# A change to a kernel

A Trainium2 kernel in Tile. Each change is traced through the code before it is run; then its result is given, and at the end why.

## The inputs

From the reference program:

~~~python
D_MODEL = 1024
BATCH = 1
SEQ = 512
DEPTH = 2
HEAD_DIM = 64
GRID_W = 64
Q_BLOCK = 128
EPS = 1e-6
NEG_BIG = -1e30
F_MIN = 1e-6
A_HEADS = 6
A_KV_HEADS = 2
ROPE_THETA = 10000.0
B_HEADS = 4
B_KEY_DIM = 64
B_CHUNK = 64
C_HEADS = 6
C_KV_HEADS = 2
C_BRANCHES = ((128, 1), (512, 4), (2048, 16))
D_FF = 2816
CONV_W = 3
A_W = A_HEADS * HEAD_DIM
B_W = B_HEADS * HEAD_DIM
B_K = B_HEADS * B_KEY_DIM
C_W = C_HEADS * HEAD_DIM
MIX_W = A_W + B_W + C_W
SPLITS = (A_W, A_KV_HEADS * HEAD_DIM, A_KV_HEADS * HEAD_DIM,
          B_K, B_K, B_K, B_W, B_W,
          C_W, C_KV_HEADS * HEAD_DIM, C_KV_HEADS * HEAD_DIM)
IN_W = sum(SPLITS)
kernel_name = "hybrid_parallel_rope_hgrn2_dilated_encoder"
_drawn_inputs = setup_inputs
def setup_inputs(seed: int = 0) -> dict:
    key = jax.random.key(seed)
    ks = jax.random.split(key, 20)
    nrm = lambda k, shape, s: jax.random.normal(k, shape, jnp.float32) * s
    return {
        "x": nrm(ks[0], (BATCH, SEQ, D_MODEL), 1.0),
        "c": nrm(ks[1], (BATCH, D_MODEL), 1.0),
        "w_ada": nrm(ks[2], (DEPTH, D_MODEL, 6 * D_MODEL), D_MODEL ** -0.5),
        "b_ada": nrm(ks[3], (DEPTH, 6 * D_MODEL), 0.01),
        "norm_g": 1.0 + nrm(ks[4], (DEPTH, 2, D_MODEL), 0.01),
        "w_in": nrm(ks[5], (DEPTH, D_MODEL, IN_W), D_MODEL ** -0.5),
        "a_q_norm": 1.0 + nrm(ks[6], (DEPTH, HEAD_DIM), 0.01),
        "a_k_norm": 1.0 + nrm(ks[7], (DEPTH, HEAD_DIM), 0.01),
        "b_lb": nrm(ks[8], (2, DEPTH, B_K), 0.5),
        "b_out_norm": 1.0 + nrm(ks[9], (DEPTH, HEAD_DIM), 0.01),
        "c_q_norm": 1.0 + nrm(ks[10], (DEPTH, HEAD_DIM), 0.01),
        "c_k_norm": 1.0 + nrm(ks[11], (DEPTH, HEAD_DIM), 0.01),
        "w_out": nrm(ks[12], (DEPTH, MIX_W, D_MODEL), MIX_W ** -0.5),
        "w_up": nrm(ks[13], (DEPTH, D_MODEL, 2 * D_FF), D_MODEL ** -0.5),
        "conv_w": nrm(ks[14], (DEPTH, CONV_W, 2 * D_FF), CONV_W ** -0.5),
        "conv_b": nrm(ks[15], (DEPTH, 2 * D_FF), 0.01),
        "w_down": nrm(ks[16], (DEPTH, D_FF, D_MODEL), D_FF ** -0.5),
    }
def setup_inputs(seed=0):
    import zlib
    import numpy as np
    out = dict(_drawn_inputs(seed))
    spreads = {}
    factors = {'norm_g': 4.774,
     'a_q_norm': 8.0,
     'a_k_norm': 8.0,
     'b_out_norm': 8.0,
     'c_q_norm': 8.0,
     'c_k_norm': 8.0,
     'conv_b': 7.222}
    for name, (base, spread) in spreads.items():
        noise = np.random.default_rng([zlib.crc32(name.encode()), seed]).standard_normal(out[name].shape)
        drawn = base * np.exp(spread * noise) if base else spread * noise
        out[name] = __import__('jax').numpy.asarray(drawn.astype(out[name].dtype))
    for name, factor in factors.items():
        out[name] = (out[name] * factor).astype(out[name].dtype)
    return out
~~~

## The kernel

This version passes the check below. Parts that the changes do not touch are left out, as marked.

~~~python
from contextlib import ExitStack
import numpy as np
import concourse.bass as bass
import concourse.tile as tile
from concourse import mybir
from concourse.masks import make_identity
from concourse._compat import with_exitstack
F32 = mybir.dt.float32
F32R = mybir.dt.float32r
BF16 = mybir.dt.bfloat16
U8 = mybir.dt.uint8
AF = mybir.ActivationFunctionType
ALU = mybir.AluOpType
AX = mybir.AxisListType
PSUM = bass.MemoryType.PSUM
P = 128
L = 2
D = 1024
KT = 8
S = 512
TT = 4
HD = 64
EPS = 1e-6
F_MIN = 1e-6
BIG = 1e30
DFF = 2816
NFF = DFF // P
LEVELS = (128, 64, 32, 16)
BASE = 8
def _cols(a):
    a = a.reshape(a.shape[:-1] + (-1, P))
    return np.moveaxis(a, -1, 0)
def _fm(w, cols):
    k = w.shape[0] // P
    out = np.stack([w[:, c] for c in cols])
    return out.reshape(len(cols), k, P, P).transpose(0, 2, 1, 3).reshape(len(cols), P, k * P)
def _tm(w, cols):
    out = np.stack([w[:, c] for c in cols])
    nb = len(cols)
    return out.reshape(nb, 4, 2, P, 512).transpose(0, 1, 3, 2, 4).reshape(nb, 4, P, 1024)
def _consts():
    half = HD // 2
# ... lines 43 to 55 left out
    mult = (d <= 64).astype(np.int64) + ((d <= 256) & (d % 4 == 0)) + ((d <= 1024) & (d % 16 == 0))
# ... lines 57 to 61 left out
    same = s // BASE == tk // BASE
# ... lines 63 to 72 left out
def _arrange(i):
# ... lines 74 to 97 left out
    o["gains"] = np.stack([np.stack([np.concatenate([np.tile(f[a][l], 6), np.tile(f[b][l], 2)])
                                     for a, b in (("a_q_norm", "a_k_norm"), ("c_q_norm", "c_k_norm"))]) for l in range(L)])
    o["lb"] = f["b_lb"].reshape(2, L, 4, 64).transpose(0, 3, 1, 2).reshape(P, L, 4)
    o["gout"] = np.tile(f["b_out_norm"].T, (2, 1))
    o.update(_consts())
    return {k: np.ascontiguousarray(v) for k, v in o.items()}
def interleave(procs, seq=None, log=None):
    live = {n: [0.0, g, sp] for n, (g, sp) in procs.items()}
    seq = iter(seq or "")
    while live:
        want = next(seq, None)
        names = sorted(live, key=lambda n: (n != want, live[n][0]))
        for n in names:
            e = live[n]
            try:
                c = next(e[1])
            except StopIteration:
                del live[n]
                break
            if c is not None:
                if log is not None:
                    log.append(n)
                e[0] += c / e[2]
                break
        else:
            raise RuntimeError("every process waits")
LOG = [[], []]
K = dict(
    speed=[(1.0, 1.0, 1.0, 0.3), (1.0, 1.0, 1.0, 0.3)],
    order=["a v c f0 q0 f1 g0 f2 q1 f3 g1", "a v c f0 q0 f1 g0 f2 q1 f3 g1"],
    seq=[None, None],
    tq0=["mm mm sc sc"] * 2, tv=["hg hg tp tp"] * 2, tq1=["mm mm hg hg"] * 2,
    side0=[1, 1, 1, 1, 1, 1, 1, 1], lside=3,
    wpri=1000, wpri0=1, xq=(), raw=3, ada=2, pb=4, hd=3, he=4, nx=0,
)
@with_exitstack
def trunk(ctx: ExitStack, tc: tile.TileContext, a, out):
    nc = tc.nc
    V, A, G, T = nc.vector, nc.scalar, nc.gpsimd, nc.tensor
    cp = ctx.enter_context(tc.tile_pool(name="cp", bufs=1))
    wp = ctx.enter_context(tc.tile_pool(name="wp", bufs=2))
    hp = ctx.enter_context(tc.tile_pool(name="hp", bufs=1))
    ps = ctx.enter_context(tc.tile_pool(name="ps", bufs=1, space=PSUM))
    def psum(tag):
        return ps.tile([P, 512], F32, tag=tag, bufs=2, name="ps_" + tag)
    def const(name, shape, src, eng=nc.scalar):
        t = cp.tile(shape, F32, name=name)
        eng.dma_start(out=t, in_=src)
        return t
    csb = const("csb", [P, D], a["c"].broadcast_to([P, D]))
    xs = []
    for k in range(KT):
        t = hp.tile([P, S], F32, tag="x", bufs=8, name="x")
        (nc.scalar if k in K["xq"] else nc.sync).dma_start(out=t, in_=a["x"][k])
        xs.append(t)
    b_ada = const("b_ada", [P, L, 48], a["b_ada"], nc.sync)
    norm_g = const("norm_g", [P, L, 2, KT], a["norm_g"], nc.sync)
    last_silu = A.activation(out=csb, in_=csb, func=AF.Silu)
    ones = cp.tile([P, P], F32, name="ones")
    G.memset(ones, 1.0)
    epsc = cp.tile([P, 1], F32, name="epsc")
    G.memset(epsc, EPS)
    wpri = [K["wpri0"]]
    def wload(src, n):
        with tc.high_priority(offset=wpri[0]):
            return wload_(src, n)
    def wload_(src, n):
        raw = wp.tile([P, 1024], F32, tag="raw", bufs=K["raw"], name="raw")
        nc.sync.dma_start(out=raw[:, :n], in_=src)
        hi = wp.tile([P, 1024], F32R, tag="whi", bufs=2, name="whi")
        A.copy(out=hi[:, :n], in_=raw[:, :n])
        lo = wp.tile([P, 1024], F32R, tag="wlo", bufs=2, name="wlo")
        V.tensor_tensor(out=lo[:, :n], in0=raw[:, :n], in1=hi[:, :n].bitcast(F32), op=ALU.subtract)
        return hi, lo
    def dense_fm(acc, src, rhs, k0=0, n=None):
        have = len(rhs)
        n = n or have
        for k0 in range(k0, have, 8):
            nk = min(8, have - k0)
            hi, lo = wload(src[:, k0 * P:(k0 + nk) * P], nk * P)
            for k in range(nk):
                sl = slice(k * P, (k + 1) * P)
                rh, rl = rhs[k0 + k]
                first, last = k0 + k == 0, k0 + k == n - 1
                T.matmul(acc, hi[:, sl], rh, start=first, stop=False)
                T.matmul(acc, hi[:, sl], rl, start=False, stop=False)
                T.matmul(acc, lo[:, sl], rh, start=False, stop=last)
            yield 0.65 * nk
    def dense_tm(accs, src, lhs):
        for c in range(4):
            hi, lo = wload(src[c], 1024)
            for k in range(2):
                kt = 2 * c + k
                lh, ll = lhs[kt]
                wh, wl = hi[:, k * 512:(k + 1) * 512], lo[:, k * 512:(k + 1) * 512]
                for t in range(TT):
                    sl = slice(t * P, (t + 1) * P)
                    T.matmul(accs[t], lh[:, sl], wh, start=kt == 0, stop=False)
                    T.matmul(accs[t], ll[:, sl], wh, start=False, stop=False)
                    T.matmul(accs[t], lh[:, sl], wl, start=False, stop=kt == KT - 1)
            yield 5.2
    def split(x, hi, lo):
        A.copy(out=hi, in_=x)
        V.tensor_tensor(out=lo, in0=x, in1=hi.bitcast(F32), op=ALU.subtract)
    modc = [cp.tile([P, 48], F32, name=f"modc{l}") for l in range(L)]
    def ada(l, j, side=False, w=None, after=None):
        if w is None:
            w = wp.tile([P, D], F32, tag="ada", bufs=K["ada"], name="adaw")
        nc.sync.dma_start(out=w, in_=a["w_ada"][l, j])
        col = modc[l][:, j:j + 1]
        if side:
            G.tensor_tensor(out=w, in0=w, in1=csb, op=ALU.mult)
            with tc.issue_after(after.ins) if after else ExitStack():
                A.activation(out=w, in_=w, func=AF.Copy, accum_out=col)
            G.tensor_tensor(out=col, in0=col, in1=b_ada[:, l, j:j + 1], op=ALU.add)
        else:
            V.tensor_tensor_reduce(out=w, in0=w, in1=csb, scale=1.0, scalar=b_ada[:, l, j:j + 1], op0=ALU.mult, op1=ALU.add,
                                   accum_out=col)
    def hpair():
        hi = hp.tile([P, S], F32R, tag="h", bufs=16, name="h_hi")
        lo = hp.tile([P, S], F32R, tag="h", bufs=16, name="h_lo")
        return hi, lo
    def inv_rms(dst, src, n):
        A.activation(out=dst, in_=src, func=AF.Ln, scale=1.0 / n, bias=epsc[:, 0:1])
        return A.activation(out=dst, in_=dst, func=AF.Exp, scale=-0.5)
    class Norm:
        def __init__(self, new, l, which, both=False):
            self.new, self.l, self.w, self.n, self.both = new, l, which, 0, both
            self.ga = cp.tile([P, KT], F32, tag="ga", name="ga")
            self.acc = None
        def total(self, sq, start, stop):
            if self.acc is None:
                self.acc = psum("tp")
            T.matmul(self.acc, ones, sq, start=start, stop=stop)
        def square(self, x):
            sq = self.new("sq", 3)
            if self.n % 2 and self.both:
                V.tensor_tensor(out=sq, in0=x, in1=x, op=ALU.mult)
            else:
                A.activation(out=sq, in_=x, func=AF.Square)
            if self.n == 0:
                self.ssq = sq
            elif self.n < KT - 1:
                V.tensor_tensor(out=sq, in0=self.ssq, in1=sq, op=ALU.add)
                self.ssq = sq
            else:
                self.total(self.ssq, True, False)
                self.total(sq, False, True)
            self.n += 1
        def rms(self, after=None):
            self.rb = self.new("rb", 1)
            if after is None:
                inv_rms(self.rb, self.acc, D)
                return
            with tc.issue_after(after.ins):
                pre = A.preload_act_table_set("natural_log_exp_and_others")
            with tc.issue_after(pre.ins):
                return inv_rms(self.rb, self.acc, D)
        def gains(self, k0, k1):
            sc = modc[self.l][:, 24 * self.w + 8:24 * self.w + 16]
            V.scalar_tensor_tensor(out=self.ga[:, k0:k1], in0=sc[:, k0:k1], scalar=1.0, in1=norm_g[:, self.l, self.w, k0:k1],
                                   op0=ALU.add, op1=ALU.mult)
        def scaled(self, k, z, x):
            G.tensor_scalar(out=z, in0=x, scalar1=self.ga[:, k:k + 1], scalar2=1.0, op0=ALU.mult, op1=ALU.mult)
        def finish(self, k, z):
            sh = modc[self.l][:, 24 * self.w + k:24 * self.w + k + 1]
            hi, lo = hpair()
            self.last = A.activation(out=hi, in_=z, func=AF.Identity, bias=sh)
            V.scalar_tensor_tensor(out=lo, in0=z, scalar=sh, in1=hi.bitcast(F32), op0=ALU.add, op1=ALU.subtract)
            return hi, lo
    def late(name, shape, dt=F32):
        return cp.tile(shape, dt, name=name)
    conv = late("conv", [P, L, NFF, 2, 4])
    rope = late("rope", [P, 2, TT, HD])
    blk = late("blk", [P, P])
    role = late("role", [P, 2])
# ... lines 274 to 277 left out
    rst = late("rst", [P, S], BF16)
    masks = late("masks", [P, 6, TT, P], U8)
    lbe, lb, lbc, sm = (late(n, [P, L, 4]) for n in ("lbe", "lb", "lbc", "sm"))
    lbm, lbs, cum = (late(n, [P, 4]) for n in ("lbm", "lbs", "cum"))
    def constants(mf, rf, after):
        mf = mf[:, 0:6 * P].rearrange("p (n s) -> p n s", s=P)
        with tc.issue_after(after.ins):
# ... lines 285 to 287 left out
        V.tensor_copy(out=rst, in_=rf)
        V.tensor_copy(out=masks, in_=mf.unsqueeze(2).broadcast_to([P, 6, TT, P]))
        V.tensor_tensor(out=lbm, in0=lbr[:, 0], in1=lbr[:, 1], op=ALU.max)
        for l in range(L):
            V.tensor_tensor(out=lbe[:, l], in0=lbr[:, l], in1=lbm, op=ALU.subtract)
        A.activation(out=lbe, in_=lbe, func=AF.Exp)
        V.tensor_tensor(out=lbs, in0=lbe[:, 0], in1=lbe[:, 1], op=ALU.add)
        V.reciprocal(out=lbs, in_=lbs)
        V.tensor_tensor(out=sm, in0=lbe, in1=lbs.unsqueeze(1).broadcast_to([P, L, 4]), op=ALU.mult)
        V.tensor_copy(out=cum, in_=sm[:, 0])
        V.tensor_tensor(out=lb[:, 0], in0=cum, in1=sm[:, 0], op=ALU.subtract)
# ... lines 299 to 301 left out
        V.tensor_scalar(out=lbc, in0=lb, scalar1=-1.0, scalar2=1.0, op0=ALU.mult, op1=ALU.add)
    hs = []
    for l in range(L):
        xd = a["x"] if l == 0 else xdram
        with tc.tile_pool(name=f"mix{l}", bufs=1) as mp:
            vst = mp.tile([P, TT, 4, 2, HD], F32R, name="vst")
            bi = mp.tile([P, TT, 4, HD], F32, name="bi")
            sgs, fs, qs, done = {}, {}, {}, set()
            os_ = []
            def w(tag, bufs=1, dt=F32, n=512):
                return mp.tile([P, n], dt, tag=tag, bufs=bufs, name=tag)
            def need(*keys):
                while not all(k in done for k in keys):
                    yield None
            def sigmoid(dst, src):
                A.activation(out=dst, in_=src, func=AF.Exp, scale=-1.0)
                A.activation(out=dst, in_=dst, func=AF.Ln, bias=1.0)
                A.activation(out=dst, in_=dst, func=AF.Exp, scale=-1.0)
            tags = dict(sq=("p", K["pb"]), rb=("hqq", 1))
            nm_ = Norm(lambda tag, bufs: w(*tags[tag]), 0, 0, both=True) if l == 0 else None
            def first():
                nm = nm_
                for k in range(KT):
                    nm.square(xs[k])
                rms = nm.rms(last_silu)
                os_.extend(hp.tile([P, S], F32, tag="x", bufs=8, name="o") for _ in range(KT))
                room = []
                for k in range(2 * KT):
                    r = k % 6
                    room.append(None if r < 2 else mp.tile([P, D], F32, tag=("pth", "ptl")[r % 2], bufs=2, name="adaw"))
                for k in range(KT):
                    ada(0, 8 + k, w=room[2 * k])
                    ada(0, k, side=K["side0"][k], w=room[2 * k + 1], after=rms)
                    nm.gains(k, k + 1)
                    z = w("hE", K["he"])
                    V.scalar_tensor_tensor(out=z, in0=xs[k], scalar=nm.ga[:, k:k + 1], in1=nm.rb, op0=ALU.mult, op1=ALU.mult)
                    hs.append(nm.finish(k, z))
                    yield
            def proj_f(h):
                acc = psum("mm")
                yield from dense_fm(acc, a["w_inf"][l, h], hs)
                f = w("hf", 2)
                sigmoid(f, acc)
                V.tensor_scalar(out=f, in0=f, scalar1=lbc[:, l, h:h + 1], scalar2=lb[:, l, h:h + 1], op0=ALU.mult, op1=ALU.add)
                V.tensor_scalar(out=f, in0=f, scalar1=F_MIN, scalar2=None, op0=ALU.max)
                fs[h] = f
                done.add(f"f{h}")
            def proj_q(i):
                acc = psum("mm")
                yield from dense_fm(acc, a["w_inf"][l, 4 + i], hs)
                for j in range(2):
                    q = w("hq", 2)
                    A.copy(out=q[0:64], in_=acc[64 * j:64 * j + 64])
                    A.copy(out=q[64:128], in_=acc[64 * j:64 * j + 64])
                    qs[2 * i + j] = q
                done.add(f"q{i}")
            def proj_g(i):
                acc = psum("mm")
                yield from dense_fm(acc, a["w_inf"][l, 6 + i], hs)
                sg = w("sg", 2)
                sigmoid(sg, acc)
                V.scalar_tensor_tensor(out=sg, in0=sg, scalar=gout[:, l:l + 1], in1=acc, op0=ALU.mult, op1=ALU.mult)
                sgs[i] = sg
                done.add(f"g{i}")
            def proj_v():
                accs = [psum(g) for g in K['tv'][l].split()]
                yield from dense_tm(accs, a["w_int"][l, 0], hs)
                for t in range(TT):
                    src = accs[t][:, 0:256].rearrange("p (h d) -> p h d", d=HD)
                    A.copy(out=vst[:, t, :, 0, :], in_=src)
                    V.tensor_tensor(out=vst[:, t, :, 1, :], in0=src, in1=vst[:, t, :, 0, :].bitcast(F32), op=ALU.subtract)
                    A.copy(out=bi[:, t], in_=accs[t][:, 256:512].rearrange("p (h d) -> p h d", d=HD))
                done.add("v")
            def proj_qk(m, xgs):
                accs = [psum(g) for g in (K['tq0'], K['tq1'])[m][l].split()]
                yield from dense_tm(accs, a["w_int"][l, 1 + m], hs)
                gq = w("gq")
                nc.scalar.dma_start(out=gq, in_=a["gains"][l, m:m + 1, :].broadcast_to([P, 512]))
                G.tensor_scalar(out=gq[:, 0:384], in0=gq[:, 0:384], scalar1=(0.125, -0.125)[m], scalar2=1.0,
                                op0=ALU.mult, op1=ALU.mult)
                v3 = lambda z: z.rearrange("p (h d) -> p h d", d=HD)
                v5 = lambda z: z.rearrange("p (h g s d) -> p h g s d", g=2, s=2, d=16)
                sss, mine = [], []
                for t in range(TT):
                    acc = accs[t]
                    xg = os_[5 * m + t] if t < 3 else w("qxg")
                    V.tensor_tensor(out=xg, in0=acc, in1=gq, op=ALU.mult)
                    sq = w("p", K['pb'])
                    A.activation(out=sq, in_=acc, func=AF.Square)
                    ss = mp.tile([P, 8], F32, tag="qss", bufs=4, name="qss")
                    V.tensor_reduce(out=ss, in_=v3(sq), axis=AX.X, op=ALU.add)
                    sss.append(ss)
                    mine.append(xg)
                    yield 0.5
                for t in range(TT):
                    ss, xg = sss[t], mine[t]
                    rs = mp.tile([P, 3, 8], F32, tag="qrs", bufs=2, name="qrs")
                    r_, v_, u_ = rs[:, 0], rs[:, 1], rs[:, 2]
                    inv_rms(r_, ss, HD)
                    V.tensor_scalar(out=v_, in0=ss, scalar1=1.0 / HD, scalar2=EPS, op0=ALU.mult, op1=ALU.add)
                    V.tensor_tensor(out=u_, in0=r_, in1=r_, op=ALU.mult)
                    V.tensor_tensor(out=u_, in0=u_, in1=v_, op=ALU.mult)
                    V.tensor_scalar(out=u_, in0=u_, scalar1=-0.5, scalar2=1.5, op0=ALU.mult, op1=ALU.add)
                    V.tensor_tensor(out=r_, in0=r_, in1=u_, op=ALU.mult)
                    if m == 0:
                        t1 = w("p", K['pb'])
                        t2 = w("p", K['pb'])
                        G.tensor_tensor(out=v3(t1), in0=v3(xg), in1=rope[:, 0, t].unsqueeze(1).broadcast_to([P, 8, HD]), op=ALU.mult)
                        sn = rope[:, 1, t].rearrange("p (g s d) -> p g s d", s=2, d=16)
                        for g in range(2):
                            G.tensor_tensor(out=v5(t2)[:, :, g], in0=v5(xg)[:, :, g, ::-1, :],
                                            in1=sn[:, g].unsqueeze(1).broadcast_to([P, 8, 2, 16]), op=ALU.mult)
                        V.tensor_tensor(out=xg, in0=t1, in1=t2, op=ALU.add)
                    V.tensor_tensor(out=v3(xg), in0=v3(xg), in1=r_.unsqueeze(2).broadcast_to([P, 8, HD]), op=ALU.mult)
                    xgs.append(xg)
                    yield 0.5
                done.add(f"qk{m}")
            def stack(g, xgs, stacks):
                grp = mp.tile([P, 5, S], F32R, tag="qkT", bufs=2, name="qkT")
                stacks[g] = grp
                for t in range(TT):
                    xg = xgs[t]
                    qv = xg[:, 192 * g:192 * g + 192].rearrange("p (h d) -> p h d", d=HD)
                    kv = xg[:, 384 + 64 * g:448 + 64 * g]
                    kb = kv.unsqueeze(1).broadcast_to([P, 2, HD])
                    st = mp.tile([P, 5, 2, HD], F32R, tag="qkst", bufs=2, name="qkst")
                    A.copy(out=st[:, 0:3, 0], in_=qv)
                    V.tensor_tensor(out=st[:, 0:3, 1], in0=qv, in1=st[:, 0:3, 0].bitcast(F32), op=ALU.subtract)
                    A.copy(out=st[:, 3], in_=kb)
                    V.tensor_tensor(out=st[:, 4], in0=kb, in1=st[:, 3].bitcast(F32), op=ALU.subtract)
                    sl = slice(t * P, (t + 1) * P)
                    fl = lambda n: st[:, n].rearrange("p c d -> p (c d)").bitcast(F32)
                    tp = psum("tp")
                    for n in range(4):
                        T.transpose(tp[:, n * P:(n + 1) * P], fl(n), ident)
                    A.copy(out=grp[:, 0:4, sl], in_=tp.rearrange("p (n q) -> p n q", q=P))
                    tp = psum("tp")
                    T.transpose(tp[:, 0:P], fl(4), ident)
                    A.copy(out=grp[:, 4, sl], in_=tp[:, 0:P])
                    yield 1.5
            def attend(m, h, stacks):
# ... lines 443 to 448 left out
                for t in range(TT):
                    sl = slice(t * P, (t + 1) * P)
                    if t % 2 == 0:
                        pth = mp.tile([P, TT, 2 * P], F32R, tag="pth", bufs=2, name="pth")
                        ptl = mp.tile([P, TT, 2 * P], F32R, tag="ptl", bufs=2, name="ptl")
# ... lines 454 to 456 left out
                    mx = mp.tile([P, 4], F32, tag="mx", bufs=4, name="mx")
# ... lines 458 to 483 left out
                tmp = mp.tile([64, S], F32, tag="p", bufs=K['pb'], name="avt")
# ... lines 485 to 488 left out
            def hgrn(h):
# ... lines 490 to 550 left out
                dc = mp.tile([P, 4], F32, tag="hdc", bufs=1, name="hdc")
# ... lines 552 to 568 left out
                st = mp.tile([P, TT, HD], F32, tag="hst", bufs=1, name="hst")
# ... lines 570 to 589 left out
            def hgrn_out(i):
                o = os_[3 + i]
                sq = w("hE", K['he'])
                A.activation(out=sq, in_=o, func=AF.Square)
                acc = psum("hg")
                T.matmul(acc, blk, sq, start=True, stop=True)
                inv_rms(sq, acc, HD)
                V.tensor_tensor(out=sq, in0=sq, in1=sgs[i], op=ALU.mult)
                V.tensor_tensor(out=o, in0=o, in1=sq, op=ALU.mult)
                yield 3.0
            def b_side():
                for i in range(2):
                    yield from need(f"q{i}")
                    for j in range(2):
                        yield from need(f"f{2 * i + j}")
                        yield from hgrn(2 * i + j)
                    yield from need(f"g{i}")
                    yield from hgrn_out(i)
                done.add("b")
            xgA, xgC, stA, stC = [], [], {}, {}
            def a_side():
                yield from need("qk0")
                yield from stack(0, xgA, stA)
                yield from stack(1, xgA, stA)
                yield from need("v")
                for h in range(3):
                    yield from attend(0, h, stA)
                yield from need("qk1")
                yield from stack(0, xgC, stC)
                for h in range(3, 6):
                    yield from attend(0, h, stA)
                done.add("a")
                yield from stack(1, xgC, stC)
                for h in range(6):
                    yield from attend(1, h, stC)
            ms, waccs = [], []
            def dense():
                jobs = dict(f0=proj_f(0), f1=proj_f(1), f2=proj_f(2), f3=proj_f(3), q0=proj_q(0), q1=proj_q(1), g0=proj_g(0),
                            g1=proj_g(1), v=proj_v(), a=proj_qk(0, xgA), c=proj_qk(1, xgC))
                order = K['order'][l].split()
                if l == 0:
                    nf = first()
                    head = [jobs[n] for n in order[:2]]
                    for c in range(4):
                        next(nf)
                        next(nf)
                        if c == 1:
                            constants(w("tab", 2, n=896), w("hkT"), nm_.last)
                        for g in head:
                            yield next(g)
                    wpri[0] = K["wpri"]
                for n in order:
                    g = jobs[n]
                    yield from g
                yield from need("a", "b")
                for k in range(5):
                    ms.append(hpair())
                    split(os_[k], *ms[k])
                for f in range(4):
                    acc = psum(("mm", "hg")[f // 2])
                    waccs.append(acc)
                    yield from dense_fm(acc, a["w_out"][l, f], ms, n=8)
            def late_ada():
                if l == 0:
                    yield from need("v")
                    for n, j in enumerate(list(range(16, 24)) + list(range(32, 40)) + list(range(24, 32))):
                        ada(0, j, side=K["lside"] and n % K["lside"] == 1)
                        yield 1.2
            if l > 0:
                os_.extend(hp.tile([P, S], F32, tag="x", bufs=8, name="o") for _ in range(KT))
            sp = K["speed"][l]
            interleave(dict(d=(dense(), sp[0]), b=(b_side(), sp[1]), a=(a_side(), sp[2]), m=(late_ada(), sp[3])), K["seq"][l], LOG[l])
            for k in range(5, KT):
                ms.append(hpair())
                split(os_[k], *ms[k])
        with tc.tile_pool(name=f"nrmb{l}", bufs=1) as np_:
            new = lambda tag, bufs: np_.tile([P, S], F32, tag=tag, bufs=bufs, name=tag)
            nm = Norm(new, l, 1)
            nm.gains(0, KT)
            xs, zs = [], []
            for k in range(KT):
                t = hp.tile([P, S], F32, tag="x", bufs=8, name="x")
                nc.scalar.dma_start(out=t, in_=xd[k])
                if k < 4:
                    acc = waccs[k]
                    for _ in dense_fm(acc, a["w_out"][l, k], ms, k0=5, n=8):
                        pass
                else:
                    acc = psum(("mm", "sc")[k // 2 % 2])
                    for _ in dense_fm(acc, a["w_out"][l, k], ms):
                        pass
                V.scalar_tensor_tensor(out=t, in0=acc, scalar=modc[l][:, 16 + k:17 + k], in1=t, op0=ALU.mult, op1=ALU.add)
                xs.append(t)
                nm.square(t)
                zs.append(new("xg", KT))
                nm.scaled(k, zs[k], t)
            nm.rms()
            hs = []
            for k in range(KT):
                V.tensor_tensor(out=zs[k], in0=zs[k], in1=nm.rb, op=ALU.mult)
                hs.append(nm.finish(k, zs[k]))
        adas = []
        if l == 0:
            adas += [(0, j) for j in range(40, 48)]
        if l + 1 < L:
            adas += [(l + 1, j) for j in list(range(8, 16)) + list(range(8)) + list(range(16, 48))]
        total, traced = len(adas), 0
        with tc.tile_pool(name=f"ffn{l}", bufs=1) as fp:
            acts = []
            def conv_u(acc, i, j):
                wv = lambda n: conv[:, l, i, j, n:n + 1]
                u = fp.tile([P, S], F32, tag=f"u{j}", bufs=2, name="u")
                A.activation(out=u, in_=acc, func=AF.Identity, scale=wv(1), bias=wv(3))
                V.scalar_tensor_tensor(out=u[:, 1:S], in0=acc[:, 0:S - 1], scalar=wv(0), in1=u[:, 1:S], op0=ALU.mult, op1=ALU.add)
                V.scalar_tensor_tensor(out=u[:, 0:S - 1], in0=acc[:, 1:S], scalar=wv(2), in1=u[:, 0:S - 1], op0=ALU.mult, op1=ALU.add)
                return u
            for i in range(NFF):
                us = []
                for j in range(2):
                    acc = psum(("mm", "sc")[i % 2])
                    for _ in dense_fm(acc, a["w_up"][l, 2 * i + j], hs):
                        pass
                    us.append(conv_u(acc, i, j))
                last_silu = A.activation(out=us[0], in_=us[0], func=AF.Silu)
                G.tensor_tensor(out=us[0], in0=us[0], in1=us[1], op=ALU.mult)
                hi = fp.tile([P, S], F32R, tag="ahi", bufs=NFF, name="ahi")
                lo = fp.tile([P, S], F32R, tag="alo", bufs=NFF, name="alo")
                split(us[0], hi, lo)
                acts.append((hi, lo))
                while adas and total - len(adas) < total * (i + 1) * 2 / (3 * NFF):
                    ada(*adas.pop(0))
            with tc.tile_pool(name=f"nrma{l}", bufs=1) as np_:
                if l + 1 < L:
                    xdram = nc.dram_tensor(f"xd{l}", (KT, P, S), F32, kind="Internal").ap()
                    new = lambda tag, bufs: np_.tile([P, S], F32, tag=tag, bufs=bufs, name=tag)
                    nm = Norm(new, l + 1, 0)
                    hs, zs = [], []
                for k in range(KT):
                    acc = psum("mm")
                    for _ in dense_fm(acc, a["w_down"][l, k], acts):
                        if adas:
                            ada(*adas.pop(0))
                    V.scalar_tensor_tensor(out=xs[k], in0=acc, scalar=modc[l][:, 40 + k:41 + k], in1=xs[k], op0=ALU.mult, op1=ALU.add)
                    if l == L - 1:
                        nc.scalar.dma_start(out=out[k], in_=xs[k])
                    else:
                        nc.scalar.dma_start(out=xdram[k], in_=xs[k])
                        nm.square(xs[k])
                        if not k:
                            nm.gains(0, KT)
                        zs.append(hp.tile([P, S], F32, tag="h", bufs=16, name="xg"))
                        nm.scaled(k, zs[k], xs[k])
                while adas:
                    ada(*adas.pop(0))
                if l + 1 < L:
                    nm.rms(last_silu)
                    for k in range(KT):
                        z = new("z", 2)
                        V.tensor_tensor(out=z, in0=zs[k], in1=nm.rb, op=ALU.mult)
                        hs.append(nm.finish(k, z))
def build(nc, arrays):
    args = {}
    for name, v in arrays.items():
        args[name] = nc.dram_tensor(f"in_{name}", v.shape, mybir.dt.from_np(v.dtype), kind="ExternalInput").ap()
    out = nc.dram_tensor("out_0", (KT, P, S), F32, kind="ExternalOutput").ap()
    with tile.TileContext(nc) as tc:
        trunk(tc, args, out)
def kernel(**inputs):
    import concourse.bacc as bacc
    from concourse.bass_utils import run_bass_kernel_spmd as run
    nc = bacc.Bacc("TRN2", target_bir_lowering=False, num_devices=1)
    arrays = _arrange(inputs)
    build(nc, arrays)
    r = run(nc, [{f"in_{k}": v for k, v in arrays.items()}], core_ids=[0])
    y = np.asarray(r.results[0]["out_0"])
    return np.ascontiguousarray(y.transpose(2, 0, 1).reshape(1, S, D))
~~~

## The check

Each version is built for the chip and then run in the instruction-level simulator with its race detector on. The run must end, and the outputs must be finite and agree with the reference within bounds. A version can fail by a data race, a semaphore race, a deadlock, NaN or inf, wrong values, a read of memory that it has not written, or a refusal by the build. The simulator fills memory that was never written with NaN and refuses most reads of bytes that still belong to an earlier tile. Tile gives a tile its slot at its first write; tiles of one tag take their slots in the order in which the code first writes them, while other ready work may be reordered; a deadlock over slots is found when the kernel is built. The race detector takes semaphore waits and drains, with what follows from them, as order. Queue order serves between TensorE's matmuls and transposes, except in the row-tile case below; on another engine it does not order a compute instruction's write after an earlier compute instruction's read, whatever the distance. It also counts as data races, when nothing orders them, two engines on one PSUM bank and 32-partition quadrant, reads included; two matmuls from different row tiles of one tiling mode into one bank and quadrant; and two Pool instructions in which different Q7 cores both read or both write the same 16 partitions, the cores being counted from each operand's start partition. A wait on an engine's compute instruction covers its earlier compute instructions. Most reads of SBUF or PSUM bytes last written under another tensor's name are refused, padding included.

## Change 1, to the kernel above

~~~diff
--- before.py
+++ after.py
@@ -27,6 +27,7 @@
 NFF = DFF // P
 LEVELS = (128, 64, 32, 16)
 BASE = 8
+ALL, HALVES = slice(0, S), (slice(0, S // 2), slice(S // 2, S))
 def _cols(a):
     a = a.reshape(a.shape[:-1] + (-1, P))
     return np.moveaxis(a, -1, 0)
@@ -128,7 +129,7 @@
     seq=[None, None],
     tq0=["mm mm sc sc"] * 2, tv=["hg hg tp tp"] * 2, tq1=["mm mm hg hg"] * 2,
     side0=[1, 1, 1, 1, 1, 1, 1, 1], lside=3,
-    wpri=1000, wpri0=1, xq=(), raw=3, ada=2, pb=4, hd=3, he=4, nx=0,
+    wpri=1000, wpri0=1, xq=(), raw=3, ada=2, pb=4, hd=3, he=4, wo=["05 15 25 35"] * 2, wob="mm mm hg hg mm mm sc sc".split(),
 )
 @with_exitstack
 def trunk(ctx: ExitStack, tc: tile.TileContext, a, out):
@@ -158,12 +159,15 @@
     epsc = cp.tile([P, 1], F32, name="epsc")
     G.memset(epsc, EPS)
     wpri = [K["wpri0"]]
+    def wraw(src, n):
+        raw = wp.tile([P, 1024], F32, tag="raw", bufs=K["raw"], name="raw")
+        nc.sync.dma_start(out=raw[:, :n], in_=src)
+        return raw
     def wload(src, n):
         with tc.high_priority(offset=wpri[0]):
             return wload_(src, n)
     def wload_(src, n):
-        raw = wp.tile([P, 1024], F32, tag="raw", bufs=K["raw"], name="raw")
-        nc.sync.dma_start(out=raw[:, :n], in_=src)
+        raw = wraw(src, n)
         hi = wp.tile([P, 1024], F32R, tag="whi", bufs=2, name="whi")
         A.copy(out=hi[:, :n], in_=raw[:, :n])
         lo = wp.tile([P, 1024], F32R, tag="wlo", bufs=2, name="wlo")
@@ -183,18 +187,35 @@
                 T.matmul(acc, hi[:, sl], rl, start=False, stop=False)
                 T.matmul(acc, lo[:, sl], rh, start=False, stop=last)
             yield 0.65 * nk
-    def dense_tm(accs, src, lhs):
-        for c in range(4):
-            hi, lo = wload(src[c], 1024)
+    def dense_half(acc, hi, lo, rhs, k0, n, sl):
+        for k in range(hi.shape[-1] // P):
+            rh, rl = (t[:, sl] for t in rhs[k0 + k])
+            wsl = slice(k * P, (k + 1) * P)
+            T.matmul(acc[:, sl], hi[:, wsl], rh, start=k0 + k == 0, stop=False)
+            T.matmul(acc[:, sl], hi[:, wsl], rl, start=False, stop=False)
+            T.matmul(acc[:, sl], lo[:, wsl], rh, start=False, stop=k0 + k == n - 1)
+    def dense_tm(accs, src, lhs, halves=False):
+        def go(c, hi, lo, ts):
             for k in range(2):
                 kt = 2 * c + k
                 lh, ll = lhs[kt]
                 wh, wl = hi[:, k * 512:(k + 1) * 512], lo[:, k * 512:(k + 1) * 512]
-                for t in range(TT):
+                for t in ts:
                     sl = slice(t * P, (t + 1) * P)
                     T.matmul(accs[t], lh[:, sl], wh, start=kt == 0, stop=False)
                     T.matmul(accs[t], ll[:, sl], wh, start=False, stop=False)
                     T.matmul(accs[t], lh[:, sl], wl, start=False, stop=kt == KT - 1)
+        c0 = 0
+        if halves:
+            ws = [wload(src[c], 1024) for c in range(2)]
+            for ts in ((0, 1), (2, 3)):
+                for c in range(2):
+                    go(c, *ws[c], ts)
+                    yield 2.6
+            c0 = 2
+        for c in range(c0, 4):
+            hi, lo = wload(src[c], 1024)
+            go(c, hi, lo, range(TT))
             yield 5.2
     def split(x, hi, lo):
         A.copy(out=hi, in_=x)
@@ -222,49 +243,47 @@
         return A.activation(out=dst, in_=dst, func=AF.Exp, scale=-0.5)
     class Norm:
         def __init__(self, new, l, which, both=False):
-            self.new, self.l, self.w, self.n, self.both = new, l, which, 0, both
+            self.new, self.l, self.w, self.both = new, l, which, both
             self.ga = cp.tile([P, KT], F32, tag="ga", name="ga")
-            self.acc = None
-        def total(self, sq, start, stop):
+            self.acc, self.rb, self.sq = None, None, []
+        def total(self, sq, sl, start, stop):
             if self.acc is None:
                 self.acc = psum("tp")
-            T.matmul(self.acc, ones, sq, start=start, stop=stop)
-        def square(self, x):
-            sq = self.new("sq", 3)
-            if self.n % 2 and self.both:
-                V.tensor_tensor(out=sq, in0=x, in1=x, op=ALU.mult)
+            T.matmul(self.acc[:, sl], ones, sq[:, sl], start=start, stop=stop)
+        def square(self, k, x, sl=ALL):
+            if len(self.sq) == k:
+                self.sq.append(self.new("sq", 3))
+            sq = self.sq[k]
+            if k % 2 and self.both:
+                V.tensor_tensor(out=sq[:, sl], in0=x[:, sl], in1=x[:, sl], op=ALU.mult)
             else:
-                A.activation(out=sq, in_=x, func=AF.Square)
-            if self.n == 0:
-                self.ssq = sq
-            elif self.n < KT - 1:
-                V.tensor_tensor(out=sq, in0=self.ssq, in1=sq, op=ALU.add)
-                self.ssq = sq
-            else:
-                self.total(self.ssq, True, False)
-                self.total(sq, False, True)
-            self.n += 1
-        def rms(self, after=None):
-            self.rb = self.new("rb", 1)
-            if after is None:
-                inv_rms(self.rb, self.acc, D)
-                return
-            with tc.issue_after(after.ins):
-                pre = A.preload_act_table_set("natural_log_exp_and_others")
-            with tc.issue_after(pre.ins):
-                return inv_rms(self.rb, self.acc, D)
+                A.activation(out=sq[:, sl], in_=x[:, sl], func=AF.Square)
+            if 0 < k < KT - 1:
+                V.tensor_tensor(out=sq[:, sl], in0=self.sq[k - 1][:, sl], in1=sq[:, sl], op=ALU.add)
+            elif k == KT - 1:
+                self.total(self.sq[k - 1], sl, True, False)
+                self.total(sq, sl, False, True)
+        def rms(self, after=None, sl=ALL):
+            if self.rb is None:
+                self.rb = self.new("rb", 1)
+            with ExitStack() as es:
+                if after is not None:
+                    with tc.issue_after(after.ins):
+                        pre = A.preload_act_table_set("natural_log_exp_and_others")
+                    es.enter_context(tc.issue_after(pre.ins))
+                return inv_rms(self.rb[:, sl], self.acc[:, sl], D)
         def gains(self, k0, k1):
             sc = modc[self.l][:, 24 * self.w + 8:24 * self.w + 16]
             V.scalar_tensor_tensor(out=self.ga[:, k0:k1], in0=sc[:, k0:k1], scalar=1.0, in1=norm_g[:, self.l, self.w, k0:k1],
                                    op0=ALU.add, op1=ALU.mult)
         def scaled(self, k, z, x):
             G.tensor_scalar(out=z, in0=x, scalar1=self.ga[:, k:k + 1], scalar2=1.0, op0=ALU.mult, op1=ALU.mult)
-        def finish(self, k, z):
+        def finish(self, k, z, pair, sl=ALL):
             sh = modc[self.l][:, 24 * self.w + k:24 * self.w + k + 1]
-            hi, lo = hpair()
+            hi, lo = (t[:, sl] for t in pair)
+            z = z[:, sl]
             self.last = A.activation(out=hi, in_=z, func=AF.Identity, bias=sh)
             V.scalar_tensor_tensor(out=lo, in0=z, scalar=sh, in1=hi.bitcast(F32), op0=ALU.add, op1=ALU.subtract)
-            return hi, lo
     def late(name, shape, dt=F32):
         return cp.tile(shape, dt, name=name)
     conv = late("conv", [P, L, NFF, 2, 4])
@@ -322,7 +341,7 @@
             def first():
                 nm = nm_
                 for k in range(KT):
-                    nm.square(xs[k])
+                    nm.square(k, xs[k])
                 rms = nm.rms(last_silu)
                 os_.extend(hp.tile([P, S], F32, tag="x", bufs=8, name="o") for _ in range(KT))
                 room = []
@@ -335,7 +354,8 @@
                     nm.gains(k, k + 1)
                     z = w("hE", K["he"])
                     V.scalar_tensor_tensor(out=z, in0=xs[k], scalar=nm.ga[:, k:k + 1], in1=nm.rb, op0=ALU.mult, op1=ALU.mult)
-                    hs.append(nm.finish(k, z))
+                    hs.append(hpair())
+                    nm.finish(k, z, hs[k])
                     yield
             def proj_f(h):
                 acc = psum("mm")
@@ -374,7 +394,7 @@
                 done.add("v")
             def proj_qk(m, xgs):
                 accs = [psum(g) for g in (K['tq0'], K['tq1'])[m][l].split()]
-                yield from dense_tm(accs, a["w_int"][l, 1 + m], hs)
+                yield from dense_tm(accs, a["w_int"][l, 1 + m], hs, l > 0 and m == 0)
                 gq = w("gq")
                 nc.scalar.dma_start(out=gq, in_=a["gains"][l, m:m + 1, :].broadcast_to([P, 512]))
                 G.tensor_scalar(out=gq[:, 0:384], in0=gq[:, 0:384], scalar1=(0.125, -0.125)[m], scalar2=1.0,
@@ -622,7 +642,15 @@
                 yield from stack(1, xgC, stC)
                 for h in range(6):
                     yield from attend(1, h, stC)
-            ms, waccs = [], []
+                    if h % 2:
+                        done.add(f"o{5 + h // 2}")
+            ms, waccs = [], {}
+            room = [(t, n) for t, n in (("hE", K["he"]), ("hd", K["hd"]), ("hb", 1), ("hat", 1), ("hkT", 1), ("hqq", 1), ("hf", 2),
+                                        ("hq", 2), ("sg", 2), ("gq", 1)) for _ in range(n)]
+            def mixed(n):
+                while len(ms) < n:
+                    ms.append([w(*room.pop(0), F32R) for _ in range(2)])
+                    split(os_[len(ms) - 1], *ms[-1])
             def dense():
                 jobs = dict(f0=proj_f(0), f1=proj_f(1), f2=proj_f(2), f3=proj_f(3), q0=proj_q(0), q1=proj_q(1), g0=proj_g(0),
                             g1=proj_g(1), v=proj_v(), a=proj_qk(0, xgA), c=proj_qk(1, xgC))
@@ -642,13 +670,16 @@
                     g = jobs[n]
                     yield from g
                 yield from need("a", "b")
-                for k in range(5):
-                    ms.append(hpair())
-                    split(os_[k], *ms[k])
-                for f in range(4):
-                    acc = psum(("mm", "hg")[f // 2])
-                    waccs.append(acc)
-                    yield from dense_fm(acc, a["w_out"][l, f], ms, n=8)
+                for e in K["wo"][l].split():
+                    f, n = int(e[0]), int(e[1])
+                    if n > 5:
+                        yield from need(f"o{n - 1}")
+                    mixed(n)
+                    acc, k0 = waccs.get(f, (None, 0))
+                    if acc is None:
+                        acc = psum(K["wob"][f])
+                    yield from dense_fm(acc, a["w_out"][l, f], ms[:n], k0=k0, n=KT)
+                    waccs[f] = acc, n
             def late_ada():
                 if l == 0:
                     yield from need("v")
@@ -659,35 +690,41 @@
                 os_.extend(hp.tile([P, S], F32, tag="x", bufs=8, name="o") for _ in range(KT))
             sp = K["speed"][l]
             interleave(dict(d=(dense(), sp[0]), b=(b_side(), sp[1]), a=(a_side(), sp[2]), m=(late_ada(), sp[3])), K["seq"][l], LOG[l])
-            for k in range(5, KT):
-                ms.append(hpair())
-                split(os_[k], *ms[k])
-        with tc.tile_pool(name=f"nrmb{l}", bufs=1) as np_:
-            new = lambda tag, bufs: np_.tile([P, S], F32, tag=tag, bufs=bufs, name=tag)
+            mixed(KT)
+            new = lambda tag, _: w("p", K["pb"])
+            zs = []
+            for t in ("pth", "ptl", "pth", "ptl"):
+                z = mp.tile([P, 2, S], F32, tag=t, bufs=2, name="xg")
+                zs += [z[:, 0], z[:, 1]]
             nm = Norm(new, l, 1)
             nm.gains(0, KT)
-            xs, zs = [], []
+            xs = []
             for k in range(KT):
                 t = hp.tile([P, S], F32, tag="x", bufs=8, name="x")
                 nc.scalar.dma_start(out=t, in_=xd[k])
-                if k < 4:
-                    acc = waccs[k]
-                    for _ in dense_fm(acc, a["w_out"][l, k], ms, k0=5, n=8):
-                        pass
-                else:
-                    acc = psum(("mm", "sc")[k // 2 % 2])
-                    for _ in dense_fm(acc, a["w_out"][l, k], ms):
-                        pass
-                V.scalar_tensor_tensor(out=t, in0=acc, scalar=modc[l][:, 16 + k:17 + k], in1=t, op0=ALU.mult, op1=ALU.add)
                 xs.append(t)
-                nm.square(t)
-                zs.append(new("xg", KT))
-                nm.scaled(k, zs[k], t)
-            nm.rms()
-            hs = []
-            for k in range(KT):
-                V.tensor_tensor(out=zs[k], in0=zs[k], in1=nm.rb, op=ALU.mult)
-                hs.append(nm.finish(k, zs[k]))
+            def residual(k, acc, sl=ALL):
+                t = xs[k]
+                V.scalar_tensor_tensor(out=t[:, sl], in0=acc[:, sl], scalar=modc[l][:, 16 + k:17 + k], in1=t[:, sl], op0=ALU.mult, op1=ALU.add)
+                nm.square(k, t, sl)
+                nm.scaled(k, zs[k][:, sl], t[:, sl])
+            for k in range(KT - 2):
+                acc, k0 = waccs.get(k, (None, 0))
+                if acc is None:
+                    acc = psum(K["wob"][k])
+                for _ in dense_fm(acc, a["w_out"][l, k], ms, k0=k0, n=KT):
+                    pass
+                residual(k, acc)
+            last = [(k, psum(K["wob"][k]), *wload(a["w_out"][l, k], D)) for k in range(KT - 2, KT)]
+            hs = [hpair() for _ in range(KT)]
+            for sl in HALVES:
+                for k, acc, hi, lo in last:
+                    dense_half(acc, hi, lo, ms, 0, KT, sl)
+                    residual(k, acc, sl)
+                nm.rms(None, sl)
+                for k in range(KT):
+                    V.tensor_tensor(out=zs[k][:, sl], in0=zs[k][:, sl], in1=nm.rb[:, sl], op=ALU.mult)
+                    nm.finish(k, zs[k], hs[k], sl)
         adas = []
         if l == 0:
             adas += [(0, j) for j in range(40, 48)]
@@ -704,12 +741,18 @@
                 V.scalar_tensor_tensor(out=u[:, 0:S - 1], in0=acc[:, 1:S], scalar=wv(2), in1=u[:, 0:S - 1], op0=ALU.mult, op1=ALU.add)
                 return u
             for i in range(NFF):
+                accs = [psum(("mm", "sc")[i % 2]) for _ in range(2)]
+                if i == 0:
+                    ws = [wload(a["w_up"][l, j], D) for j in range(2)]
+                    for sl in HALVES:
+                        for j in range(2):
+                            dense_half(accs[j], *ws[j], hs, 0, KT, sl)
                 us = []
                 for j in range(2):
-                    acc = psum(("mm", "sc")[i % 2])
-                    for _ in dense_fm(acc, a["w_up"][l, 2 * i + j], hs):
-                        pass
-                    us.append(conv_u(acc, i, j))
+                    if i:
+                        for _ in dense_fm(accs[j], a["w_up"][l, 2 * i + j], hs):
+                            pass
+                    us.append(conv_u(accs[j], i, j))
                 last_silu = A.activation(out=us[0], in_=us[0], func=AF.Silu)
                 G.tensor_tensor(out=us[0], in0=us[0], in1=us[1], op=ALU.mult)
                 hi = fp.tile([P, S], F32R, tag="ahi", bufs=NFF, name="ahi")
@@ -724,29 +767,47 @@
                     new = lambda tag, bufs: np_.tile([P, S], F32, tag=tag, bufs=bufs, name=tag)
                     nm = Norm(new, l + 1, 0)
                     hs, zs = [], []
-                for k in range(KT):
+                def residual(k, acc, sl=ALL):
+                    V.scalar_tensor_tensor(out=xs[k][:, sl], in0=acc[:, sl], scalar=modc[l][:, 40 + k:41 + k], in1=xs[k][:, sl],
+                                           op0=ALU.mult, op1=ALU.add)
+                    if l + 1 < L:
+                        nm.square(k, xs[k], sl)
+                        if len(zs) == k:
+                            zs.append(hp.tile([P, S], F32, tag="h", bufs=16, name="xg"))
+                        nm.scaled(k, zs[k][:, sl], xs[k][:, sl])
+                for k in range(KT if l == L - 1 else KT - 1):
                     acc = psum("mm")
                     for _ in dense_fm(acc, a["w_down"][l, k], acts):
                         if adas:
                             ada(*adas.pop(0))
-                    V.scalar_tensor_tensor(out=xs[k], in0=acc, scalar=modc[l][:, 40 + k:41 + k], in1=xs[k], op0=ALU.mult, op1=ALU.add)
-                    if l == L - 1:
-                        nc.scalar.dma_start(out=out[k], in_=xs[k])
-                    else:
-                        nc.scalar.dma_start(out=xdram[k], in_=xs[k])
-                        nm.square(xs[k])
-                        if not k:
-                            nm.gains(0, KT)
-                        zs.append(hp.tile([P, S], F32, tag="h", bufs=16, name="xg"))
-                        nm.scaled(k, zs[k], xs[k])
+                    if k == 0 and l + 1 < L:
+                        nm.gains(0, KT)
+                    residual(k, acc)
+                    nc.scalar.dma_start(out=(out if l == L - 1 else xdram)[k], in_=xs[k])
                 while adas:
                     ada(*adas.pop(0))
                 if l + 1 < L:
-                    nm.rms(last_silu)
-                    for k in range(KT):
-                        z = new("z", 2)
-                        V.tensor_tensor(out=z, in0=zs[k], in1=nm.rb, op=ALU.mult)
-                        hs.append(nm.finish(k, z))
+                    k = KT - 1
+                    src = a["w_down"][l, k]
+                    ws = [(8 * c, *wload(src[:, c * D:(c + 1) * D], D)) for c in range(2)]
+                    with tc.high_priority(offset=wpri[0]):
+                        raw = wraw(src[:, 2 * D:DFF], DFF - 2 * D)
+                        for c, n in ((16, 4), (20, 2)):
+                            hi, lo = (fp.tile([P, S], F32R, tag=f"u{j}", bufs=2, name="wu")[:, 0:n * P] for j in range(2))
+                            split(raw[:, (c - 16) * P:(c - 16 + n) * P], hi, lo)
+                            ws.append((c, hi, lo))
+                    acc = psum("mm")
+                    hs = [hpair() for _ in range(KT)]
+                    for n, sl in enumerate(HALVES):
+                        for c, hi, lo in ws:
+                            dense_half(acc, hi, lo, acts, c, NFF, sl)
+                        residual(k, acc, sl)
+                        nm.rms(None if n else last_silu, sl)
+                        for i in range(KT):
+                            z = new("z", 2)
+                            V.tensor_tensor(out=z[:, sl], in0=zs[i][:, sl], in1=nm.rb[:, sl], op=ALU.mult)
+                            nm.finish(i, z, hs[i], sl)
+                    nc.scalar.dma_start(out=xdram[k], in_=xs[k])
 def build(nc, arrays):
     args = {}
     for name, v in arrays.items():
~~~

### Trace

1. Hunks, in order.
 - `ALL`, `HALVES`: column slices 0:512, and 0:256 with 256:512.
 - `K`: `nx` goes; `wo` and `wob` arrive (`wob`: PSUM tags for w_out).
 - `wraw` is cut out of `wload_` (tag raw, 3 slots).
 - `dense_half` is new: matmuls over half a PSUM bank. `dense_tm` gains a halves branch.
 - `Norm`: `square`, `rms` and `finish` take a slice, `square` also k, with the pair passed in to `finish`.
 - `first`, `proj_qk`: callers adapted; m == 0 of layer 1 uses halves.
 - `attend` loop: sets "o5" to "o7". `mixed` places ms in mix tags as F32R. `dense` walks `wo`.
 - The nrmb pool goes: sq and rb sit in tag p, zs in pth/ptl; w_out blocks 6 and 7 are run in halves.
 - FFN: the first w_up pair is run in halves.
 - Layer 0 tail: the last w_down block is run in halves, with the z, hs and zs tiles.

2. `mixed`: is there enough room? Tag slots are hE 4, hd 3, hb 1, hat 1, hkT 1, hqq 1, hf 2, hq 2, sg 2, gq 1, 18 in all; 8 pairs need 16. It first runs after `need("a", "b")`, so f, q, sg and the hgrn_out reads are already traced, and those slots come free without needing ms. `w(*room.pop(0), F32R)` maps to tag, bufs, dtype correctly. Any remaining use of these tags inside `attend` is among lines left out; nothing printed objects.

3. w_out accumulation. Entries "05 15 25 35" give f = 0..3 with k tiles 0..4 and `n=KT`, so start falls at k = 0 and stop does not yet fall. The later call has k0 = 5, have = 8: one load of `src[:, 640:1024]`, k = 5, 6, 7, stop at 7. Blocks 0,1 hold both mm banks and 2,3 both hg banks. Blocks 4,5 reuse mm after residuals 0 and 1; blocks 6,7 take sc. The norm sum takes tp. No bank is wanted twice, and this closes.

4. Half-bank groups. Does the second half's `start` spoil the first half? The Trainium skill's PSUM page states that `first_mm` clears the written bits of the whole 2 KiB bank, not data. In `dense_half` the first half's group for one acc runs k = 0..7 through its stop before the second half's first matmul on that acc. PE matmuls complete in program order, so no half-0 addition follows the clear. The norm's `total` has the same order: two matmuls on columns 0:256, later two on 256:512. The w_up case goes accs[0], accs[1] on half 0, then both on half 1: the same. In the w_down tail, `ws` covers c = 0, 8, 16, 20 with 8+8+4+2 = 22 = NFF tiles, start at 0 and stop at 21. The reads of half 0 by VectorE or ScalarE against writes of half 1 in the same bank are serialized by Tile's bank tracking.

5. `Norm.square` slots. At k = 7 sq[6] and sq[7] are live over both halves. In nrmb block 6 also keeps sq[5] live, since `self.sq[5][:, sl]` is read in half 1. That is sq5, sq6, sq7 and rb in tag p of 4 slots: it fits. In the layer 0 tail, only block 7 is halved: sq6 and sq7, of 3. It fits.

6. nrmb's zs: four tiles [P, 2, 512] in pth/ptl, 2 slots each, all live to the end, outside tag h. hs then takes 16 tiles of tag h, whose 16 slots were held by the mix-phase hs; the last reader of that is the projections, already past. Both halves of zs can stay live while all hs are written. Closed by `tag=t, bufs=2, name="xg"`.

7. w_up first pair and w_down weights. `wload` twice fills whi 2 and wlo 2, held over both halves; the next load waits on the half-1 matmuls, which need no further weights. In the w_down tail the third piece uses u0 and u1 for (16, 4) and (20, 2), two slots each; no later u tile exists in that layer. The halves branch of `dense_tm` likewise holds two pairs and then loads c = 2, 3. These close.

8. The layer 0 tail: is the zs there also outside tag h? No: `zs.append(hp.tile([P, S], F32, tag="h", bufs=16, name="xg"))`. Eight zs tiles take 8 of the 16 slots once the w_up input hs are done with; zs[7] is first written in `residual(7, acc, sl)` of half 0, before any new hs. The old code read each zs whole, `in0=zs[k]`, so zs[0..3] were finished by the time pair 4 was written. Now each zs[i] is read as `zs[i][:, sl]` in both halves.

9. Slots by hand, half 0. zs hold 8. finish(0) writes hs[0] hi and lo: 10 held. finish(1): 12. finish(2): 14. finish(3): 16. finish(4) must first-write hs[4] hi: every slot of tag h is held by zs[0..7] and hs[0..3]. hs[0..3] live on into layer 1. The earliest slot to come back is that of zs[0], whose release depends on all of its accessors, among them the `V.tensor_tensor` of half 1, i = 0.

10. Could the scheduler run that half-1 read ahead of finish(4)? Its inputs do not need hs[4]: the half-1 matmuls read acts and ws into acc, and residual and rms do not touch the new hs. Its output is the obstacle: `z = new("z", 2)`, a fresh z in each trip. Tile first-writes tiles of one tag in code order. z0..z3 are consumed by finish(0..3). z4 and z5 take the two slots; finish(4) waits for a tag h slot, so z4 is not released, and finish(5) comes behind hs[4] in tag h order. z6 needs the slot of z4. The half-1 product for zs[0] is the ninth z, behind z6 and z7.

11. Chain: hs[4] waits on zs[0]'s release; that on the ninth z; that on z6; z6 on z4's release; z4 on finish(4), which is the write of hs[4]. The cycle is closed on every schedule, as no other holder of tag h or z is due to let go. It is a layer 0 path (`if l + 1 < L`), always traced.

12. Weighing. PSUM halves, ms room, weights and the nrmb norm hold in the printed lines, and no operand is newly illegal for its engine: GpSimd's `scaled` reads SBUF only. The one fault found is certain and surfaces when slots are assigned at build, before any simulation. Forecast: a slot deadlock over tags h and z at the end of layer 0's FFN.

Verdict before the run: it deadlocks (chance of passing: 3 in 100).

### Result

The version deadlocked.

~~~text
DeadlockException: Deadlock detected!
Tile whi_6494 (needed by I-6495, InstTensorCopy from kernel.py::172) is waiting for a slot of tag 'whi' (without tag= or offset=, a tile's tag is its name) of pool 'wp' (bufs=2); all of that tag's slots are held by whi_6434, whi_6440.
Tile h_hi_6189 (needed by I-6293, InstActivation from kernel.py::285) is waiting for a slot of tag 'h' of pool 'hp' (bufs=16); all of that tag's slots are held by h_hi_6181, h_hi_6183, h_hi_6185, h_hi_6187, h_lo_6182, h_lo_6184, h_lo_6186, h_lo_6188, xg_5558, xg_5659, xg_5760, xg_5861, xg_5962, xg_6063, xg_6155, xg_6269.
Tile z_6299 (needed by I-6300, InstTensorTensor from kernel.py::808) is waiting for a slot of tag 'z' (without tag= or offset=, a tile's tag is its name) of pool 'nrma0' (bufs=2); all of that tag's slots are held by z_6291, z_6295.
Tile raw_6784 (needed by I-6785, InstDMACopy from kernel.py::164) is waiting for a slot of tag 'raw' (without tag= or offset=, a tile's tag is its name) of pool 'wp' (bufs=3); all of that tag's slots are held by raw_6492, raw_6522, raw_6640.
If the tiles on a line above must be live at the same time, raise bufs= for their tag or give some of them another tag.
  line 823, in kernel: build(nc, arrays)
  line 816, in build: with tile.TileContext(nc) as tc:
~~~

## Trying a fix

Steps 8 to 11 found this. The message's tag h holders are eight xg plus four pairs, `h_hi_6181` to `h_lo_6188`; `h_hi_6189` is hs[4], awaited by I-6293, and `z_6299` is the seventh z, behind z_6291 and z_6295. The whi and raw lines belong to layer 1's loads, downstream.

~~~diff
--- before.py
+++ after.py
@@ -767,13 +767,11 @@
                     new = lambda tag, bufs: np_.tile([P, S], F32, tag=tag, bufs=bufs, name=tag)
                     nm = Norm(new, l + 1, 0)
-                    hs, zs = [], []
                 def residual(k, acc, sl=ALL):
                     V.scalar_tensor_tensor(out=xs[k][:, sl], in0=acc[:, sl], scalar=modc[l][:, 40 + k:41 + k], in1=xs[k][:, sl],
                                            op0=ALU.mult, op1=ALU.add)
+                    nc.scalar.dma_start(out=(out if l == L - 1 else xdram)[k][:, sl], in_=xs[k][:, sl])
                     if l + 1 < L:
                         nm.square(k, xs[k], sl)
-                        if len(zs) == k:
-                            zs.append(hp.tile([P, S], F32, tag="h", bufs=16, name="xg"))
-                        nm.scaled(k, zs[k][:, sl], xs[k][:, sl])
+                        nm.scaled(k, xs[k][:, sl], xs[k][:, sl])
                 for k in range(KT if l == L - 1 else KT - 1):
                     acc = psum("mm")
@@ -784,5 +782,4 @@
                         nm.gains(0, KT)
                     residual(k, acc)
-                    nc.scalar.dma_start(out=(out if l == L - 1 else xdram)[k], in_=xs[k])
                 while adas:
                     ada(*adas.pop(0))
@@ -806,7 +803,6 @@
                         for i in range(KT):
                             z = new("z", 2)
-                            V.tensor_tensor(out=z[:, sl], in0=zs[i][:, sl], in1=nm.rb[:, sl], op=ALU.mult)
+                            V.tensor_tensor(out=z[:, sl], in0=xs[i][:, sl], in1=nm.rb[:, sl], op=ALU.mult)
                             nm.finish(i, z, hs[i], sl)
-                    nc.scalar.dma_start(out=xdram[k], in_=xs[k])
 def build(nc, arrays):
     args = {}
~~~

Scaling in place in `xs[k]`, whose original is stored and squared first, leaves all 16 slots of tag h for the eight new pairs and adds no memory. Both z slots then keep turning over. The x tiles live until the half-1 products, but layer 1 first writes its own x tiles only after those. Layer 1 reloads the stored data from `xdram`. The risks are the half-width stores of block 7 and a numeric or race fault that the build failure hid. Chance of passing: 85 in 100.

The patched version passed the check.

The run confirms that all slots of tag h suffice for the eight pairs once the scaled residuals stay in `xs`, and that both half-width stores of block 7 are read back rightly; the patched version was not run on a chip. The patch cures the fault and keeps the halves. It adds some order: Pool's scaling now waits for the store and the square of its block, and `xs` holds tag x longer. The other halved norm keeps its zs outside tag h.

## Why change 1 failed

The rule is Tile's: a tile gets its slot at its first write, tiles of one tag are first written in code order, and a slot comes back only after the last use of its tile.

In the passing kernel the same tag held zs, but `V.tensor_tensor(out=z, in0=zs[k], in1=nm.rb, op=ALU.mult)` read each whole, once, so pairs 0 to 3 took the eight other slots and pairs 4 to 7 could take those of zs already consumed.

On a chip. The build stops while the instructions are being ordered, so no program exists and nothing reaches a chip.

The trace in hindsight. Steps 8 to 11 decided it and hold. On step 8's "zs[0..3] were finished by the time pair 4 was written": the z tiles are first written in code order on one engine, so z4, which finish(4) read in the old code, came after the reads of zs[0..3]; pair 4 needed two of their slots. Step 2's room sum of 18 against 16 is right, but rested on left-out lines; the patched version was built with it, so the room sufficed. The patched version still runs `residual(k, acc, sl)` by halves and passes, which supports the half-bank groups of step 4.

To carry over. When a loop over whole tiles is split into two passes over halves, recount every tag whose old tiles gave up slots to new ones inside the loop: the old tiles now live until the second pass, whose scratch tiles queue behind the first pass's.
